# A change to a kernel

A Trainium2 kernel in raw Bass. Each change is traced through the code before it is run; then its result is given, and at the end why.

## The inputs

From the reference program:

~~~python
D_MODEL = 1024
BATCH = 1
SEQ = 512
DEPTH = 1
D_CONV = 1024
CONV_K = 31
D_RNN = 1280
LRU_HEADS = 16
LRU_BLOCK = D_RNN // LRU_HEADS
LRU_CONV_K = 4
LRU_C = 8.0
D_FF = ((int(math.ceil(8 * D_MODEL / 3)) + 255) // 256) * 256
IN_SPLITS = (2 * D_CONV, D_RNN, D_RNN, D_MODEL, D_MODEL)
D_IN = sum(IN_SPLITS)
EPS = 1e-6
D_FF_2 = 2816
N_MOD = 9
GLA_HEADS = 4
GLA_DK = D_MODEL // 2
GLA_DV = D_MODEL
GLA_HK = GLA_DK // GLA_HEADS
GLA_HV = GLA_DV // GLA_HEADS
GLA_RANK = 16
GLA_TAU = 16.0
GLA_CHUNK = 64
FOX_HEADS = 16
FOX_HD = D_MODEL // FOX_HEADS
FOX_W = FOX_HEADS * FOX_HD
Q_BLOCK = 128
SPLITS = (GLA_DK, GLA_DK, GLA_DV, GLA_RANK, GLA_DV, FOX_W, FOX_W, FOX_W, FOX_HEADS, D_MODEL, D_MODEL)
IN_COLS = 2 * GLA_DK + 2 * GLA_DV + GLA_RANK + 3 * FOX_W + FOX_HEADS + 2 * D_MODEL
_drawn_inputs = setup_inputs
def setup_inputs(seed=0):
    out = dict(first_inputs(seed))
    for name, value in second_inputs(seed + 1).items():
        if name != "x":
            out[name + "_2"] = value
    return out
def setup_inputs(seed=0):
    import zlib
    import numpy as np
    out = dict(_drawn_inputs(seed))
    spreads = {}
    factors = {'norm1_g': 4.742,
     'b_in': 2.683,
     'conv_dw_b': 10.443,
     'conv_ln_g': 28.54,
     'conv_ln_b': 29.64,
     'conv_b_out': 20.989,
     'lru_conv_b': 3.307,
     'lru_ba': 29.467,
     'lru_bx': 25.29,
     'norm2_g': 11.569,
     'norm_f_g': 2.668,
     'g_post_2': 3.064,
     'b_a_2': 4.912,
     'b_f_2': 52.408,
     'g_gla_2': 64.879,
     'w_pb_2': 4.3}
    for name, (base, spread) in spreads.items():
        noise = np.random.default_rng([zlib.crc32(name.encode()), seed]).standard_normal(out[name].shape)
        drawn = base * np.exp(spread * noise) if base else spread * noise
        out[name] = __import__('jax').numpy.asarray(drawn.astype(out[name].dtype))
    for name, factor in factors.items():
        out[name] = (out[name] * factor).astype(out[name].dtype)
    return out
~~~

## The kernel

This version passes the check below. Parts that the changes do not touch are left out, as marked.

~~~python
import math
from contextlib import ExitStack
import concourse.bass as bass
from concourse import mybir
F32 = mybir.dt.float32
F32R = mybir.dt.float32r
I32 = mybir.dt.int32
U8 = mybir.dt.uint8
ACT = mybir.ActivationFunctionType
ALU = mybir.AluOpType
AX_X = mybir.AxisListType.X
ds = bass.ds
P = 128
T = 512
D = 1024
KD = D // P
D_RNN = 1280
KR = D_RNN // P
HEADS_LRU, LRU_BLOCK = 16, 80
TAPS, LTAPS = 31, 4
FF = 2816
FA, FB = 12, 10
# ... lines 23 to 27 left out
UNITS = 4 * FOX_HEADS
STEPS = UNITS // 2
RING, SRING, AHEAD = 8, 4, 3
# ... lines 31 to 50 stand in the diff
    order += [("qka", 16, 8), ("low", 2, 0), ("va", 16, 8), ("rv", 64, 32), ("qkb", 32, 16),
              ("pa", 16, 16), ("pb", 16, 8), ("wout", 16, 8)] + seven(3)
    plan, p, t = {}, 0, 0
    for name, panels, tiles in order:
        plan[name] = (p, t, panels, tiles)
        p += panels
        t += tiles
    total = p
# ... lines 59 to 65 stand in the diff
LIES = [("win", 0, 72, 0), ("gates0", 0, 10, 104), ("ga", 0, 16, 72), ("gates1", 0, 10, 122), ("gb", 0, 16, 88),
        ("lruo", 0, 20, 140), ("convo", 0, 8, 114), ("convo", 8, 8, 132)]
X_FINAL = 2 * KD
def is_given(p):
    for name in PRODUCTS:
        first, _, panels, _ = PLAN[name]
# ... lines 72 to 76 left out
def sums_before(p):
    n = 0
    for name in PRODUCTS:
# ... lines 80 to 95 stand in the diff
        first, _, panels, _ = PLAN[name]
        cuts += [c for c in (first, first + panels) if lo < c < hi]
    cuts = sorted(set(cuts))
    return list(zip(cuts, cuts[1:]))
NPANELS = NUNITS - sums_before(NUNITS)
COLS = {}
NCOLS = 0
for _n, _c in [("norm1_g", 8), ("b_in", 52), ("conv_dw_w", TAPS * 8), ("conv_dw_b", 8), ("conv_ln_g", 8),
               ("conv_ln_b", 8), ("conv_b_out", 8), ("lru_conv_w", LTAPS * 10), ("lru_conv_b", 10),
               ("lru_ba", 10), ("lru_bx", 10), ("lru_lambda", 10), ("norm2_g", 8), ("norm_f_g", 8),
               ("c_2", 8), ("b_ada_2", 72), ("g_pre_2", 24), ("g_post_2", 24), ("b_a_2", 4), ("g_gla_2", 8),
               ("b_f_2", 1)]:
# ... lines 108 to 110 left out
FILL_B = {}
_b = 0
for _n, _c in [("xb", 10), ("yb", 10), ("mix", 8), ("ffn1a", FA), ("ffn1b", FB), ("ffn2a", FA), ("ffn2b", FB), ("oa", 8),
               ("merged", 8), ("ffn3a", FA), ("ffn3b", FB)]:
    FILL_B[_n] = _b
# ... lines 116 to 128 left out
def build(nc, stream, ada, xT, cols_d, consts_d, masks_d, wa2_d, out, spill_ga, spill_gb, spill_rv):
    ctx = ExitStack()
    with ctx:
# ... lines 132 to 137 left out
        def sem(name):
            return ctx.enter_context(nc.semaphore(name))
        raw = sb("raw", [P, RING, SOME])
# ... lines 141 to 144 left out
        b_hi = sb("b_hi", [P, FA, T], F32R)
# ... lines 146 to 150 left out
        G_END = S0 + 9 * T
        G = sb("G", [P, G_END])
        sq = sb("sq", [P, 2, T])
        tmp = sb("tmp", [P, 2, T])
# ... lines 155 to 169 left out
        def tiles(at, n):
            return G[:, at:at + n * T].rearrange("p (n t) -> p n t", t=T)
# ... lines 172 to 185 left out
        VA = G[:, 12 * T:20 * T].rearrange("p (n t) -> p n t", t=D)
        B0 = X0 + KD * T
        SIL = tiles(B0 + 8 * T, 2)
        WU, WG, WALL = G[:, B0 + 8 * T:B0 + 9 * T], G[:, B0 + 9 * T:B0 + 10 * T], B0 + 8 * T
        WSUM, WFIRST = sq[:, 0, :], sq[:, 1, 0:H]
        t_hi = nc.alloc_sbuf_tensor_at("t_hi", [P, KD // 2, 4, H], F32R, offset=home["G"] + 4 * B0)
# ... lines 192 to 198 stand in the diff
        ON = G[:, B0 + 9 * T:B0 + 11 * T].rearrange("p (n t) -> p n t", t=GLA_V)
        LT = tiles(B0, 5)
        wa2 = G[0:16, B0 + 5 * T:B0 + 6 * T]
        RESET, LOW = sq[:, 0, :], sq[:, 1, :]
        E2 = [KC, EE]
        ONH = G[:, 0:8 * T].rearrange("p (h t e) -> p h t e", h=GLA_HEADS, e=GLA_V)
# ... lines 205 to 210 left out
        QH = [tiles(8 * T, 4)[:, 0:2, :], tiles(B0 + 4 * T, 4)[:, 0:2, :]]
        KH = [tiles(8 * T, 4)[:, 2:4, :], tiles(B0 + 4 * T, 4)[:, 2:4, :]]
# ... lines 213 to 223 left out
        pair = ctx.enter_context(nc.psum_tensor("bank6", [P, 2 * T], F32))
# ... lines 225 to 234 left out
        raw_landed = [sem(f"raw_landed{i}") for i in range(RING)]
# ... lines 236 to 239 left out
        a_val, a_hi_w, opa = sem("a_val"), sem("a_hi_w"), sem("opa")
        b_val, b_hi_w, opb = sem("b_val"), sem("b_hi_w"), sem("opb")
# ... lines 242 to 286 left out
        t_val, t_hi_w, t_ready = sem("t_val"), sem("t_hi_w"), sem("t_ready")
        w_first, w_free, w_silu, w_prod = sem("w_first"), sem("w_free"), sem("w_silu"), sem("w_prod")
        given_landed = [sem(f"given_landed{i}") for i in range(GIVEN_RING)]
        sums_made, made_out = sem("sums_made"), [sem(f"made_out{i}") for i in range(MADE_RING)]
        oa_t = sem("oa_t")
        ld_v = sem("ld_v")
        class Steps:
            def __init__(self, eng, s):
                self.eng, self.s, self.n, self.i, self.per = eng, s, 0, None, 0
            def next(self, ins):
                self.n += 1
                ins.then_inc(self.s, 1)
                self.eng.wait_ge(self.s, self.n if self.i is None else self.i * self.per + self.n)
# ... lines 300 to 303 left out
            def all(self):
                self.eng.wait_ge(self.s, self.n if self.i is None else self.i * self.per + self.n)
            def begin(self, i, per):
                self.i, self.per, self.at = i, per, self.n
            def end(self, turns):
# ... lines 309 to 311 left out
        def wait_used(eng, name, i, s):
            eng.wait_ge(used, i * per_turn(name)[0] + (PLAN[name][0] + s + 1 + SRING))
# ... lines 314 to 320 left out
        def wait_evac(eng, name, i, j):
            t = tile_no(name, j)
            eng.wait_ge(evac[t % 4], i * per_turn(name)[1] + (t // 4 + 2))
        def bank_of(name, j):
            return bank[tile_no(name, j) % 4]
        def evac_of(name, j):
            return evac[tile_no(name, j) % 4]
        block = ctx.enter_context(nc.Block())
        @block.sync
        def _(sp):
            def load(base, i, s, at=0):
                p = base + s
                sp.wait_ge(lo_done, i * 8 + (p + 1))
                src = stream[p + at] if isinstance(i, int) else stream[ds(i * 8 + (p + at), 1)].rearrange("a p c -> p (a c)")
                sp.dma_start(raw[:, p % RING, :], src).then_inc(raw_landed[p % RING], 16)
            def load_run(base, n, at=0):
                whole = n // 8 * 8 if n >= 16 else 0
                if whole:
                    with sp.Fori(0, whole // 8) as i:
                        for s in range(8):
# ... lines 341 to 383 stand in the diff
                    for s in range(8):
                        load(base, i, s)
                        if s == 0 and mod0 == 0:
                            sp.wait_ge(used, PLAN["mix"][0] + 2 + SRING)
                        sp.wait_ge(ada_used, i * 8 + (8 * mod0 + s + 1))
                        sp.dma_start(ADA[:, s % ADA_SLOTS, :], ada[ds(i * 8 + (8 * mod0 + s), 1)].rearrange(
                            "a p c -> p (a c)")).then_inc(ada_landed[s % ADA_SLOTS], 16)
            a, b = PLAN["gu1a"][0] + 8, PLAN["gu1b"][0] + 8
            for s in ld_x:
                sp.wait_ge(s, 16)
            for name, first, n, lies in LIES:
# ... lines 395 to 413 stand in the diff
                    sp.wait_ge(x_ready, X_FINAL + k + 1)
                else:
                    sp.wait_ge(x_pool, 2 * (k - KD + 3))
                sp.dma_start(out[:, k, :], X[:, k, :]).then_inc(out_done, 16)
            sp.wait_ge(out_done, 16 * KD)
        @block.gpsimd
        def _(pool):
# ... lines 421 to 446 left out
            for norm, stage, K in (("n1", "win", 0), ("ln", "lruo", KR), ("n2", "mix", KD), ("nf", "dn1b", FB),
                                   ("post1", "dn2b", FB), ("post2", "wout", KD), ("post3", "dn3b", FB)):
                if norm == "ln":
                    for k in range(1, KD - 1):
                        to = PLAN[stage][0] + 6 + k // 2 + AHEAD + 1
# ... lines 452 to 454 left out
                elif K:
                    for k in range(1, KD - 1):
                        to = min(PLAN[stage][0] + ((k + 1) * K - 1) // 4 + 1 + AHEAD, NUNITS)
# ... lines 458 to 460 left out
                else:
                    to = PLAN[stage][0] + (AHEAD if at else 0)
# ... lines 463 to 500 left out
        def _(act):
# ... lines 502 to 511 left out
            def tick(name, i, s, n=2):
                for x in range(s, s + n):
                    split(name, i, x + AHEAD)
# ... lines 515 to 526 left out
            def round_a(fill, val, shift=None, name=None):
                between = {0: (0,), 5: (1, 2), 6: (3, 4)} if name in ("qka", "gu3a") else {0: (0,), 5: (1,), 6: (2,), 7: (3,)}
                for k in range(KD):
# ... lines 530 to 532 left out
                    if shift is None:
                        act.activation(a_hi[:, k, :], tmp[:, k % 2, :], ACT.Copy).then_inc(a_hi_w, 1)
                    else:
# ... lines 536 to 543 stand in the diff
                if begun:
                    gates_turn(name, 0, begun)
                with act.Fori(1 if begun else 0, turns) as i:
                    gates_turn(name, i)
# ... lines 548 to 568 stand in the diff
            def gate_hi(name, i, pr, s, beside=None):
                wait_used(act, name, i, 4 + 2 * pr)
                wait_evac(act, name, i, 2 * pr + 1 - 4)
                act.activation(SIL[:, pr, :], bank_of(name, 2 * pr)[:, :], ACT.Silu).then_inc(evac_of(name, 2 * pr), 1)
                tick(name, i, s, 1)
                if beside:
                    beside()
# ... lines 576 to 586 stand in the diff
                turns, g0 = PRODUCTS[name], PAIRS_AT[name]
                sums_at = FILL_B["ffn" + name[2:]] + skip
                def first_product(i, w):
                    wait_used(act, name, i, 8 * w + 7)
                    act.wait_ge(w_free, i * 2 + (g0 + w + 2))
                    act.activation(WFIRST, bank[4 * (w % 2)][:, 0:H], ACT.Copy).then_inc(w_first, 1)
                def silu(i, w):
                    act.wait_ge(w_free, i * 2 + (g0 + w + 3))
                    act.activation(WG, WG, ACT.Silu, scale=-1.0).then_inc(w_silu, 1)
                def hi(i, w):
                    act.wait_ge(w_prod, i * 2 + (g0 + w + 1))
                    act.activation(b_hi[:, ds(i * 2 + (skip + w), 1), :].rearrange("p a t -> p (a t)"), tmp[:, w % 2, :],
                                   ACT.Copy).then_inc(b_hi_w, 1)
                def pair(i, w, before=True):
                    s = 8 * w
                    if before:
                        first_product(i, w - 1)
                    tick(name, i, s, 3)
                    if before:
                        silu(i, w - 1)
                    tick(name, i, s + 3, 1)
                    if before:
                        hi(i, w - 1)
# ... lines 610 to 618 stand in the diff
                silu(turns - 1, 1)
                hi(turns - 1, 1)
            def gates_turn(name, i, begun=0):
                for pr in range(2):
                    wide_tick(name, i, 2 * pr, begun)
                    wait_used(act, name, i, 4 + 2 * pr)
                    wait_evac(act, name, i, 2 * pr + 1 - 4)
                    act.activation(SIL[:, pr, :], bank_of(name, 2 * pr)[:, :], ACT.Silu)\
                       .then_inc(evac_of(name, 2 * pr), 1)
                    wide_tick(name, i, 2 * pr + 1)
                    wait_evac(act, name, i, 2 * pr + 1)
                    act.activation(b_hi[:, ds(i * 2 + pr, 1), :].rearrange("p a t -> p (a t)"), tmp[:, pr, :],
                                   ACT.Copy).then_inc(b_hi_w, 1)
            def ffn_down(name, K, norm, copy):
                for m in range(KD):
                    packed_tick(name, m, K)
                    if copy:
                        wait_used(act, name, 0, ((m + 1) * K - 1) // 4)
                        act.activation(Y[:, m, :], bank_of(name, m)[:, :], ACT.Copy).then_inc(evac_of(name, m), 1)
                    if norm is not None:
                        wait_evac(act, name, 0, m)
# ... lines 640 to 657 stand in the diff
                act.dma_start(X[:, 2 * j:2 * j + 2, :], xT[:, 2 * j:2 * j + 2, :]).then_inc(ld_x[j], 16)
            act.dma_start(consts[:, :, :], consts_d).then_inc(ld_c, 16)
            act.dma_start(cols[:, :], cols_d).then_inc(ld_c, 16)
            act.dma_start(G[:, 0:8 * P], masks_d.rearrange("p a b -> p (a b)")).then_inc(ld_m, 16)
# ... lines 662 to 989 left out
            act.dma_start(GA2[:, 4:8, :], spill_rv[:, 2 * KD + 4:3 * KD, :]).then_inc(ld_g2[1], 16)
            for m in range(KD + 1):
# ... lines 992 to 997 left out
                    act.activation(gb2(m), gb2(m), ACT.Sigmoid).then_inc(gate2, 1)
                if m:
# ... lines 1000 to 1006 stand in the diff
                square(NORM["post2"], m, Y[:, m, :])
                weighted_square(1, m)
            round_a("hf3", 40, lambda k: mods[:, 48 + k:49 + k], "gu3a")
# ... lines 1010 to 1014 left out
            act.activation(sq[:, 0, :], bank[6][:, :], ACT.Copy).then_inc(root_out, 1)
        @block.tensor
        def _(pe):
            def panel(name, i, s, ks, out_ps, ops, first, last, q0=0, done=True, ready=None):
                p = PLAN[name][0] + s
                pe.wait_ge(lo_done, i * per_turn(name)[0] + (p + 1 + RING))
                hi, lo = ops
# ... lines 1022 to 1034 left out
            OPA, OPB = (a_hi, a_lo), (b_hi, b_lo)
# ... lines 1036 to 1074 left out
            def wide_stage(name, ops, ready, fill, turns, later=0, late=False):
                if not later:
                    first_turn(name, ops, ready, fill, late=late)
                with pe.Fori(max(later, 1), turns) as i:
                    wide_turn(name, i, ops, ready, fill)
# ... lines 1080 to 1146 left out
            def products_pair(name, i, w, down):
# ... lines 1148 to 1150 left out
                for q in range(4):
                    k0, k1, first, last = 2 * q, 2 * q + 1, q == 0, q == 3
# ... lines 1153 to 1167 left out
                    pe.wait_ge(lo_done, i * 16 + (p + 1 + RING))
                    if first and w == 0:
                        bank_free(down, 0, 3)
                    products(bank[at + 3][:, lower], p % SRING, 0, t_hi[:, q, 0, :], t_lo[:, q, 0, :], first, last)
                    products(bank[at + 3][:, upper], p % SRING, 1, t_hi[:, q, 1, :], t_lo[:, q, 1, :], False, last)
                    products(bank[at + 1][:, upper], p % SRING, 2, t_hi[:, q, 2, :], t_lo[:, q, 2, :], False, last)
                    products(bank[at + 2][:, lower], p % SRING, 3, a_hi[:, k1, upper], a_lo[:, k1, upper], False, last)\
# ... lines 1175 to 1189 stand in the diff
                    sums_between(0, norm)
                else:
                    sum_up(norm)
            def ffn(n, norm, ada_mods, fill):
                for half, K in (("a", FA), ("b", FB)):
                    name = f"gu{n}{half}"
                    turns = K // 2
                    with_ada = 0 if not ada_mods else (6 if half == "a" else 3)
                    if with_ada:
                        m0 = 0 if half == "a" else 6
# ... lines 1200 to 1211 left out
                    if turns > with_ada:
                        first = 0 if half == "a" and not with_ada else 1
# ... lines 1214 to 1319 left out
                        tile8("gab", i, l - 4, OPA, opa, fill, False)
# ... lines 1321 to 1437 left out
                tile8("wout", 0, m, OPB, opb, FILL_B["merged"], m == 0)
# ... lines 1439 to 1444 left out
        def _(dve):
# ... lines 1446 to 1528 left out
            def cross(b, name, m):
# ... lines 1530 to 1533 left out
                if m:
                    last = m == KD - 1
# ... lines 1536 to 1541 left out
            def turn_values(fill, b, q):
                if q == 0:
                    dve.wait_ge(opa, FILL_A[fill] + KD)
                else:
                    dve.wait_ge(t_ready, 4 * b + q)
                v0, v1 = (T_SRC[:, r * T:(r + 1) * T] for r in range(2))
                out = [T_VAL[:, r * H:(r + 1) * H] for r in range(4)]
                own.next(dve.tensor_tensor(T_SRC.rearrange("p (n t) -> p n t", t=T), a_hi[:, 2 * q:2 * q + 2, :].bitcast(F32),
                                           a_lo[:, 2 * q:2 * q + 2, :].bitcast(F32), ALU.add))
                own.next(dve.tensor_tensor(out[0], v0[:, 0:H], v0[:, H:T], ALU.subtract))
                own.next(dve.tensor_tensor(out[1], v1[:, H:T], v0[:, H:T], ALU.subtract))
                own.next(dve.scalar_tensor_tensor(out=out[2], in0=out[1], scalar=-1.0, in1=v0[:, 0:H], op0=ALU.mult,
                                                  op1=ALU.subtract))
                dve.scalar_tensor_tensor(out=out[3], in0=out[2], scalar=-1.0, in1=v1[:, 0:H], op0=ALU.mult,
                                         op1=ALU.subtract).then_inc(t_val, 1)
                dve.wait_ge(t_val, 4 * b + q + 1)
            def turn_lo(b, q):
# ... lines 1559 to 1572 stand in the diff
                own.next(dve.tensor_tensor(to[2], to[0], tile[2], ALU.add))
                dve.tensor_tensor(to[3], to[2], tile[3], ALU.add).then_inc(sums_made, 1)
                dve.wait_ge(sums_made, t + 1)
            def products_pair(name, i, w, skip):
                at, g0, fill = 4 * (w % 2), PAIRS_AT[name], FILL_B["ffn" + name[2:]]
                halves = lambda v: v.rearrange("p (n t) -> p n t", t=H)
                twice = lambda v: halves(v).to_broadcast([P, 2, H])
                wait_used(dve, name, i, 8 * w + 7)
                dve.wait_ge(w_first, i * 2 + (g0 + w + 1))
                dve.wait_ge(opb, i * 2 + (fill + skip + w))
                u, v, g = (G[:, WALL + a:WALL + c] for a, c in ((0, T), (H, T), (H, 3 * H)))
                last = G[:, WALL + 3 * H:WALL + 4 * H]
                own.next(dve.tensor_tensor(halves(u), halves(bank[at + 1][:, :]), twice(WFIRST), ALU.add))
                own.next(dve.tensor_tensor(halves(WSUM), halves(bank[at + 3][:, :]), twice(v), ALU.add))
                own.next(dve.tensor_tensor(g, bank[at + 2][:, :], WSUM, ALU.add))
                dve.tensor_tensor(last, bank[at + 3][:, 0:H], WSUM[:, H:T], ALU.add).then_inc(w_free, 1)
                dve.wait_ge(w_silu, i * 2 + (g0 + w + 1))
                dve.tensor_tensor(tmp[:, w % 2, :], WU, WG, ALU.mult).then_inc(w_prod, 1)
                dve.wait_ge(b_hi_w, i * 2 + (fill + skip + w + 1))
                b_tile = ds(i * 2 + (skip + w), 1)
                dve.tensor_tensor(b_lo[:, b_tile, :].rearrange("p a t -> p (a t)"), tmp[:, w % 2, :],
                                  b_hi[:, b_tile, :].rearrange("p a t -> p (a t)").bitcast(F32),
                                  ALU.subtract).then_inc(opb, 1)
            PAIR_STEPS = 3
            def products_gates(name, skip):
                turns = PRODUCTS[name]
                with dve.Fori(0, turns) as i:
                    own.begin(i, 2 * PAIR_STEPS)
                    products_pair(name, i, 0, skip)
                    products_pair(name, i, 1, skip)
# ... lines 1603 to 1629 stand in the diff
                       .then_inc(evac_of(name, m), 1)
                    if n == 2:
                        cross(0, name, m)
            def ffn(n, with_ada):
                for half, K in (("a", FA), ("b", FB)):
                    name = f"gu{n}{half}"
                    turns = K // 2
                    ada_turns = 0 if not with_ada else (6 if half == "a" else 3)
                    at = FILL_B[f"ffn{n}{half}"]
                    mod0 = 0 if half == "a" else 6
                    if ada_turns:
# ... lines 1641 to 1658 left out
                        with dve.Fori(1, ada_turns) as i:
                            own.begin(i - 1, 3)
                            ada_turn(i, False)
                            own.end(ada_turns - 1)
                    if turns > ada_turns:
                        if ada_turns:
# ... lines 1665 to 1671 stand in the diff
                    name = f"dn{n}{half}"
                    if n == 1 and half == "b":
                        derive()
                    for m in range(KD):
# ... lines 1676 to 1681 stand in the diff
                        dve.tensor_tensor(acc[:, m, :], acc[:, m, :], bank_of(name, m)[:, :], ALU.add)\
                           .then_inc(evac_of(name, m), 1)
                        if n == 1 and half == "a" and m == 0:
                            modulation(5)
                        if n == 1 and half == "b" and m > 1:
                            add_weighted(-1, m - 1)
                        if n == 2:
                            cross(0, name, m)
                    if n == 1 and half == "b":
                        add_weighted(-1, KD - 1)
            dve.memset(ones[:, :], 1.0).then_inc(vchain, 1)
            own.n += 1
            dve.wait_ge(vchain, 1)
            for s, n in ((lo_done, RING), (used, SRING), (ada_used, ADA_SLOTS), (w_free, 2)):
# ... lines 1696 to 2155 left out
            for m in range(KD + 1):
                if m < KD:
# ... lines 2158 to 2161 left out
                    dve.wait_ge(opb, FILL_B["merged"] + m - 1)
                    dve.tensor_tensor(tmp[:, m % 2, :], bank_of("pb", m)[:, :], gb2(m), ALU.mult)\
                       .then_inc(evac_of("pb", m), 1)
                    wait_evac(dve, "pb", 0, m)
                    dve.tensor_tensor(tmp[:, m % 2, :], tmp[:, m % 2, :], GA2[:, m, :], ALU.add).then_inc(b_val, 1)
                if m:
                    dve.wait_ge(b_hi_w, FILL_B["merged"] + m)
                    dve.tensor_tensor(b_lo[:, m - 1, :], tmp[:, (m - 1) % 2, :], b_hi[:, m - 1, :].bitcast(F32),
# ... lines 2170 to 2175 stand in the diff
            seven_products(3, "hf3")
            norm_stat(NORM["post3"])
            residual(2)
def lay_panels(w):
    import numpy as np
    K, N = w.shape
# ... lines 2182 to 2185 left out
def lay_rows(w):
    K, N = w.shape
# ... lines 2188 to 2191 left out
def alternate(a, b):
    import numpy as np
    K, N = a.shape
    return np.stack([a.reshape(K, N // P, P), b.reshape(K, N // P, P)], 2).reshape(K, 2 * N)
def turns(a, b):
    import numpy as np
    return np.stack([a.reshape(-1, 8, P, SOME), b.reshape(-1, 8, P, SOME)], 1).reshape(-1, P, SOME)
def lay_gates(wa, wx, half):
    import numpy as np
    out = []
    for m in range(5 * half, 5 * half + 5):
        for w in (wa, wx):
            full = np.zeros((D_RNN + 2 * P, P), w.dtype)
            for h in range(HEADS_LRU):
                lo, hi = h * LRU_BLOCK, (h + 1) * LRU_BLOCK
# ... lines 2207 to 2212 left out
def kernel(**inputs):
# ... lines 2214 to 2230 left out
    at = np.cumsum([0, 512, 512, 1024, 16, 1024, 1024, 1024, 1024, 16, 1024, 1024])
# ... lines 2232 to 2246 left out
    given = dict(v)
# ... lines 2248 to 2269 left out
    args = [nc.dram_tensor(f"d_{n}", a.shape, mybir.dt.from_np(a.dtype), kind="ExternalInput").ap() for n, a in arrays.items()]
    args.append(nc.dram_tensor("d_out", (P, KD, T), F32, kind="ExternalOutput").ap())
    args += [nc.dram_tensor(f"spill_{n}", (P, KD, T), F32, kind="Internal").ap() for n in ("ga", "gb")]
    args.append(nc.dram_tensor("spill_rv", (P, 4 * KD, T), F32, kind="Internal").ap())
# ... lines 2274 to 2277 left out
~~~

## The check

Each version is built for the chip and then run in the instruction-level simulator with its race detector on. The run must end, and the outputs must be finite and agree with the reference within bounds. A version can fail by a data race, a semaphore race, a deadlock, NaN or inf, wrong values, a read of memory that it has not written, or a refusal by the build. The simulator fills memory that was never written with NaN and refuses most reads of bytes that still belong to an earlier tile. The race detector takes semaphore waits and drains, with what follows from them, as order. Queue order serves between TensorE's matmuls and transposes, except in the row-tile case below; on another engine it does not order a compute instruction's write after an earlier compute instruction's read, whatever the distance. It also counts as data races, when nothing orders them, two engines on one PSUM bank and 32-partition quadrant, reads included; two matmuls from different row tiles of one tiling mode into one bank and quadrant; and two Pool instructions in which different Q7 cores both read or both write the same 16 partitions, the cores being counted from each operand's start partition. A wait on an engine's compute instruction covers its earlier compute instructions. Most reads of SBUF or PSUM bytes last written under another tensor's name are refused, padding included.

## Change 1, to the kernel above

~~~diff
--- before.py
+++ after.py
@@ -31,20 +31,22 @@
 ADA_SLOTS = 4
 SOME = 4 * P
 H = T // 2
-PRODUCTS = {"wg2b": 5, "wg3b": 5}
-PLAIN_TURNS, MADE_PER_TURN = 2, 4
+PRODUCTS = {"wg2a": 3, "wg2b": 5, "wg3a": 2, "wg3b": 5}
 GIVEN_RING, MADE_RING = 4, 3
 PAIRS_AT = {}
 _w = 0
 for _n, _t in PRODUCTS.items():
     PAIRS_AT[_n] = _w
     _w += 2 * _t
+def plain_turns(n):
+    return FA // 2 - PRODUCTS[f"wg{n}a"]
 def k_panels(K, tiles):
     return -(-K * tiles // 4)
 def make_plan():
     ffn = lambda n: [(f"gu{n}a", 4 * FA, 2 * FA), (f"dn{n}a", k_panels(FA, KD), KD),
                      (f"gu{n}b", 4 * FB, 2 * FB), (f"dn{n}b", k_panels(FB, KD), KD)]
-    seven = lambda n: [(f"gu{n}a", 4 * FA, 2 * FA), (f"dn{n}a", k_panels(FA, KD), KD), (f"wg{n}b", 16 * PRODUCTS[f"wg{n}b"], 0),
+    seven = lambda n: [(f"gu{n}a", 8 * plain_turns(n), 4 * plain_turns(n)), (f"wg{n}a", 16 * PRODUCTS[f"wg{n}a"], 0),
+                       (f"dn{n}a", k_panels(FA, KD), KD), (f"wg{n}b", 16 * PRODUCTS[f"wg{n}b"], 0),
                        (f"dn{n}b", k_panels(FB, KD), KD)]
     order = [("win", 72, 36), ("gates0", 10, 10), ("ga", 16, 8), ("gates1", 10, 10), ("gb", 16, 8),
              ("lruo", k_panels(KR, KD), KD), ("convo", 16, 8), ("mix", 16, 8)] + ffn(1) + seven(2)
@@ -59,7 +61,7 @@
     p, t, panels, tiles = plan["rv"]
     plan["gab"] = (p + 8, t + 4, panels, tiles)
     return plan, total
-PER_TURN = {"rv": (16, 2), "gab": (16, 2), "wg2b": (16, 2), "wg3b": (16, 2)}
+PER_TURN = {"rv": (16, 2), "gab": (16, 2), "wg2a": (16, 2), "wg2b": (16, 2), "wg3a": (16, 2), "wg3b": (16, 2)}
 def per_turn(name):
     return PER_TURN.get(name, (8, 1))
 PLAN, NUNITS = make_plan()
@@ -80,16 +82,24 @@
         first, _, panels, _ = PLAN[name]
         n += min(max(p - first, 0), panels) // 2
     return n
-MADE_IN_ALL = 40
-def made_beside(n, p):
-    s = p - PLAN[f"gu{n}a"][0] - 8 * PLAIN_TURNS
-    turns = FA // 2 - PLAIN_TURNS
-    if s < 8 * turns:
-        return s // 8 * MADE_PER_TURN + s % 8 // 2 if s % 2 else None
-    return turns * MADE_PER_TURN + s - 8 * turns
-def made_out_at(n, m):
-    last = [len([x for x in range(MADE_IN_ALL) if x % MADE_RING == r]) for r in range(MADE_RING)]
-    return 16 * ((n - 2) * last[m % MADE_RING] + m // MADE_RING + 1)
+MADE_AT = [(2, "dn1a", x, 1) for x in range(8, 24)] + [(2, "gu1b", x, 1) for x in range(33, 40, 2)] \
+    + [(2, "dn1b", x, 1) for x in range(1, 16, 2)] + [(2, "gu2a", x, 1) for x in range(17, 24, 2)] \
+    + [(2, "dn2a", x, 2 if x % 3 == 2 else 1) for x in range(24)] \
+    + [(3, "dn2b", x, 1) for x in range(1, 16, 2)] + [(3, "wout", x, 1) for x in range(7, 15)] \
+    + [(3, "gu3a", x, 1) for x in range(17, 32, 2)] + [(3, "dn3a", x, 2 if x % 3 == 2 else 1) for x in range(24)]
+MADE, _count = [], {2: 0, 3: 0}
+for _n, _stage, _x, _many in MADE_AT:
+    for _ in range(_many):
+        MADE.append((_n, _count[_n], _stage, _x))
+        _count[_n] += 1
+assert all(_count[n] == 8 * (PRODUCTS[f"wg{n}a"] + PRODUCTS[f"wg{n}b"]) for n in (2, 3))
+MADE_LATE = ("gu2a", "dn2a", "gu3a", "dn3a")
+def made_beside(stage, x):
+    return [t for t, (_, _, at, s) in enumerate(MADE) if at == stage and s == x]
+def made_index(n, m):
+    return next(t for t, (block, k, _, _) in enumerate(MADE) if (block, k) == (n, m))
+def made_out_at(t):
+    return 16 * (t // MADE_RING + 1)
 def runs_of(lo, hi):
     cuts = [lo, hi]
     for name in PRODUCTS:
@@ -192,7 +202,15 @@
         t_lo = nc.alloc_sbuf_tensor_at("t_lo", [P, KD // 2, 4, H], F32R, offset=home["G"] + 4 * 8 * T)
         T_SRC, T_VAL = G[:, 0:2 * T], G[:, 2 * T:4 * T]
         GIVEN = tiles(16 * T, GIVEN_RING)
-        MADE = [sq[:, 0, :], sq[:, 1, :], G[:, B0 + 10 * T:B0 + 11 * T]]
+        MADE_EARLY, MADE_BESIDE = tiles(B0, MADE_RING), [sq[:, 0, :], sq[:, 1, :], G[:, B0 + 10 * T:B0 + 11 * T]]
+        def made_place(t):
+            late = MADE[t][2] in MADE_LATE
+            return MADE_BESIDE[t % MADE_RING] if late else MADE_EARLY[:, t % MADE_RING, :]
+        def made_home(n, m):
+            if n == 2:
+                return spill_rv[:, m, :] if m < 24 else spill_ga[:, m - 24, :] if m < 32 else spill_rv[:, m - 32, :]
+            return spill_gb[:, m, :] if m < 8 else spill_ga[:, m - 8, :] if m < 16 else spill_rv[:, m - 16, :] \
+                if m < 48 else spill_ga[:, m - 48, :]
         BC, KC, EE, EB, KQ, AD = (G[:, B0 + i * T:B0 + (i + 1) * T] for i in range(6))
         QX = G[:, B0 + 6 * T:B0 + 6 * T + 6 * P]
         AO = G[:, B0 + 6 * T + 6 * P:B0 + 6 * T + 12 * P]
@@ -341,43 +359,47 @@
                             load(base, i, s, at)
                 for s in range(whole, n):
                     load(base + s, 0, 0, at)
-            def halves_of(n, i, s):
-                first = PLAN[f"wg{n}b"][0]
+            def load_beside(stage, lo, hi):
+                for p in range(lo, hi):
+                    load(p, 0, 0, -sums_before(p))
+                    for t in made_beside(stage, p - PLAN[stage][0]):
+                        given_load(t)
+            def halves_of(name, i, s):
+                first = PLAN[name][0]
                 at, c = first - sums_before(first) + s % 4 // 2 * 4 + s // 4 * 2, s % 2 * 2 * P
                 if isinstance(i, int):
                     at += 8 * i
                     return stream[at:at + 2, :, c:c + 2 * P].rearrange("a p c -> p a c")
                 return stream[ds(i * 8 + at, 2), :, c:c + 2 * P].rearrange("a p c -> p a c")
-            def given_load(n, m):
-                t = MADE_IN_ALL * (n - 2) + m
-                if m >= GIVEN_RING:
+            def given_load(t):
+                n, m = MADE[t][:2]
+                if t >= GIVEN_RING:
                     sp.wait_ge(sums_made, t - GIVEN_RING + 1)
-                sp.dma_start(GIVEN[:, m % GIVEN_RING, :].rearrange("p (a c) -> p a c", c=2 * P), halves_of(n, m // 8, m % 8))\
-                  .then_inc(given_landed[m % GIVEN_RING], 16)
-            def products_turn(n, i):
-                base = PLAN[f"wg{n}b"][0]
+                if MADE[t][2] == "wout":
+                    sp.wait_ge(opb, FILL_B["merged"] + KD)
+                first = 8 * PRODUCTS[f"wg{n}a"]
+                name, k = (f"wg{n}a", m) if m < first else (f"wg{n}b", m - first)
+                sp.dma_start(GIVEN[:, t % GIVEN_RING, :].rearrange("p (a c) -> p a c", c=2 * P), halves_of(name, k // 8, k % 8))\
+                  .then_inc(given_landed[t % GIVEN_RING], 16)
+            def products_turn(name, i, sums):
+                base = PLAN[name][0]
                 for s in range(8):
                     p = base + 2 * s
                     sp.wait_ge(lo_done, i * 16 + (p + 1))
-                    sp.dma_start(raw[:, p % RING, :].rearrange("p (a c) -> p a c", c=2 * P), halves_of(n, i, s))\
+                    sp.dma_start(raw[:, p % RING, :].rearrange("p (a c) -> p a c", c=2 * P), halves_of(name, i, s))\
                       .then_inc(raw_landed[p % RING], 16)
                     p += 1
-                    if isinstance(i, int) and i == 0:
-                        m = s
-                        sp.wait_ge(made_out[m % MADE_RING], made_out_at(n, m))
                     sp.wait_ge(lo_done, i * 16 + (p + 1))
-                    if isinstance(i, int):
-                        sums = spill_rv[:, s, :] if i == 0 else spill_ga[:, s, :]
-                    else:
-                        sums = spill_rv[:, ds(i * 8 + s, 1), :].rearrange("p a t -> p (a t)")
-                    sp.dma_start(raw[:, p % RING, :], sums).then_inc(raw_landed[p % RING], 16)
-            def products_run(n):
-                products_turn(n, 0)
-                for m in range(MADE_IN_ALL - MADE_RING, MADE_IN_ALL):
-                    sp.wait_ge(made_out[m % MADE_RING], made_out_at(n, m))
-                with sp.Fori(1, 4) as i:
-                    products_turn(n, i)
-                products_turn(n, 4)
+                    sp.dma_start(raw[:, p % RING, :], sums(s)).then_inc(raw_landed[p % RING], 16)
+            def products_run(name):
+                n, k0 = int(name[2]), 0 if name[3] == "a" else 8 * PRODUCTS[name[:3] + "a"]
+                static = 1 if k0 else PRODUCTS[name]
+                for i in range(PRODUCTS[name]):
+                    if i < 2:
+                        last = made_index(n, k0 + (8 if i == 0 else 8 * PRODUCTS[name]) - 1)
+                        for t in range(last - MADE_RING + 1, last + 1):
+                            sp.wait_ge(made_out[t % MADE_RING], made_out_at(t))
+                    products_turn(name, i, lambda s: made_home(n, k0 + 8 * i + s))
             def ada_run(gu, mod0, turns):
                 base = PLAN[gu][0] + 8
                 with sp.Fori(0, turns) as i:
@@ -395,19 +417,21 @@
                 load_run(PLAN[name][0] + first, n, lies - PLAN[name][0] - first)
             load_run(PLAN["mix"][0], a - PLAN["mix"][0])
             ada_run("gu1a", 0, 6)
-            load_run(a + 48, b - a - 48)
+            load_beside("dn1a", a + 48, b - 8)
+            load_run(b - 8, 8)
             ada_run("gu1b", 6, 3)
             at = b + 24
-            for n in (2, 3):
-                first = PLAN[f"gu{n}a"][0] + 8 * PLAIN_TURNS
-                load_run(at, first - at, -sums_before(at))
-                for p in range(first, PLAN[f"wg{n}b"][0]):
-                    load(p, 0, 0, -sums_before(p))
-                    to = made_beside(n, p)
-                    if to is not None:
-                        given_load(n, to)
-                products_run(n)
-                at = PLAN[f"dn{n}b"][0]
+            for stage, n in (("gu1b", 1), ("dn1b", 1), ("gu2a", 2), ("wg2a", 2), ("dn2a", 2), ("wg2b", 2), ("dn2b", 2),
+                             ("wout", 3), ("gu3a", 3), ("wg3a", 3), ("dn3a", 3), ("wg3b", 3)):
+                first, _, panels, _ = PLAN[stage]
+                if stage == "wout":
+                    load_run(at, first - at, -sums_before(at))
+                    at = first
+                if stage in PRODUCTS:
+                    products_run(stage)
+                else:
+                    load_beside(stage, max(at, first), first + panels)
+                at = first + panels
             load_run(at, NUNITS - at, -sums_before(at))
             for k in (0, 1, 2, 6, 3, 4, 7, 5):
                 if k < KD - 2:
@@ -536,8 +560,9 @@
                         value = tmp[:, k % 2, :] if name == "gu2a" else bank[4][:, :]
                         act.activation(a_hi[:, k, :], value, ACT.Identity, bias=shift(k)).then_inc(a_hi_w, 1)
             def packed_tick(name, m, K):
-                lo, hi = -(-m * K // 4), -(-(m + 1) * K // 4)
-                tick(name, 0, lo, hi - lo)
+                for x in range(-(-m * K // 4), -(-(m + 1) * K // 4)):
+                    tick(name, 0, x, 1)
+                    made_store(name, x)
             def wide_tick(name, i, j, begun=0):
                 tick(name, i, *((begun, 5 - begun) if j == 0 else (4 + j, 1)))
             def ffn_gates(name, turns, begun=0):
@@ -548,21 +573,22 @@
             def turn_hi(b, q):
                 act.wait_ge(t_val, 4 * b + q + 1)
                 act.activation(t_hi[:, q, :, :], T_VAL.rearrange("p (n t) -> p n t", t=H), ACT.Copy).then_inc(t_hi_w, 1)
-            def made_store(n, m):
-                t = MADE_IN_ALL * (n - 2) + m
-                act.wait_ge(sums_made, t + 1)
-                to = spill_rv[:, m, :] if m < 32 else spill_ga[:, m - 32, :]
-                act.dma_start(to, MADE[m % MADE_RING]).then_inc(made_out[m % MADE_RING], 16)
+            def made_store(stage, x):
+                for t in made_beside(stage, x):
+                    act.wait_ge(sums_made, t + 1)
+                    act.dma_start(made_home(*MADE[t][:2]), made_place(t)).then_inc(made_out[t % MADE_RING], 16)
             def made_turn(n, i):
-                name, b, m0 = f"gu{n}a", n - 2, (i - PLAIN_TURNS) * MADE_PER_TURN
+                name, b = f"gu{n}a", n - 2
                 if i == 1:
                     turn_hi(b, 0)
                 for x in range(5):
                     tick(name, i, x, 1)
-                    if i >= PLAIN_TURNS and x:
-                        made_store(n, m0 + x - 1)
-                if i < 4:
-                    turn_hi(b, i)
+                    if x:
+                        made_store(name, 8 * i + 2 * x - 1)
+                    if i == 1 and x == 2:
+                        turn_hi(b, 1)
+                if i < 3:
+                    turn_hi(b, i + 1)
                 gate_hi(name, i, 0, 5)
                 tick(name, i, 6, 1)
                 gate_hi(name, i, 1, 7)
@@ -576,11 +602,11 @@
                 wait_evac(act, name, i, 2 * pr + 1)
                 act.activation(b_hi[:, 2 * i + pr, :], tmp[:, pr, :], ACT.Copy).then_inc(b_hi_w, 1)
             def made_down(n):
-                name, m0 = f"dn{n}a", (FA // 2 - PLAIN_TURNS) * MADE_PER_TURN
+                name = f"dn{n}a"
                 for m in range(KD):
                     for x in range(m * FA // 4, (m + 1) * FA // 4):
                         tick(name, 0, x, 1)
-                        made_store(n, m0 + x)
+                        made_store(name, x)
                     wait_used(act, name, 0, ((m + 1) * FA - 1) // 4)
                     act.activation(Y[:, m, :], bank_of(name, m)[:, :], ACT.Copy).then_inc(evac_of(name, m), 1)
             def products_gates(name, skip):
@@ -610,9 +636,10 @@
                     tick(name, i, s + 4, 4)
                 pair(0, 0, False)
                 pair(0, 1)
-                with act.Fori(1, turns - 1) as i:
-                    pair(i, 0)
-                    pair(i, 1)
+                if turns > 2:
+                    with act.Fori(1, turns - 1) as i:
+                        pair(i, 0)
+                        pair(i, 1)
                 pair(turns - 1, 0)
                 pair(turns - 1, 1)
                 first_product(turns - 1, 1)
@@ -640,18 +667,37 @@
                         square(norm, m, (X if norm in (NORM["n2"], NORM["nf"]) else Y)[:, m, :])
                     if norm in (NORM["nf"], NORM["post1"]):
                         weighted_square(-1 if norm == NORM["nf"] else 0, m)
+            def gates_silu(name, i, pr):
+                wait_used(act, name, i, 4 + 2 * pr)
+                wait_evac(act, name, i, 2 * pr + 1 - 4)
+                act.activation(SIL[:, pr, :], bank_of(name, 2 * pr)[:, :], ACT.Silu).then_inc(evac_of(name, 2 * pr), 1)
+            def gates_hi_b(name, i, pr):
+                wait_evac(act, name, i, 2 * pr + 1)
+                act.activation(b_hi[:, 2 * i + pr, :], tmp[:, pr, :], ACT.Copy).then_inc(b_hi_w, 1)
             def ffn(n, norm):
                 if n == 1:
                     ffn_gates("gu1a", FA // 2, 4)
                     ffn_down("dn1a", FA, None, False)
-                    ffn_gates("gu1b", FB // 2)
+                    ffn_gates("gu1b", FB // 2 - 1)
+                    for x in range(4):
+                        tick("gu1b", 4, 5 * (x > 0) + max(x - 1, 0), 1 if x else 5)
+                        made_store("gu1b", 33 + 2 * x)
+                        if x % 2:
+                            gates_hi_b("gu1b", 4, x // 2)
+                        else:
+                            gates_silu("gu1b", 4, x // 2)
                 else:
                     gates_turn(f"gu{n}a", 0, 5 if n == 3 else 4)
-                    for i in range(1, FA // 2):
+                    for i in range(1, plain_turns(n)):
                         made_turn(n, i)
+                    end = max(t for t, (_, _, stage, _) in enumerate(MADE) if stage == f"gu{n}a") + 1
+                    for t in range(end - MADE_RING, end):
+                        act.wait_ge(made_out[t % MADE_RING], made_out_at(t))
+                    products_gates(f"wg{n}a", 2 * plain_turns(n))
                     made_down(n)
-                    for r in range(MADE_RING):
-                        act.wait_ge(made_out[r], made_out_at(n, MADE_IN_ALL - MADE_RING + (r - MADE_IN_ALL) % MADE_RING))
+                    last = made_index(n, 8 * (PRODUCTS[f"wg{n}a"] + PRODUCTS[f"wg{n}b"]) - 1)
+                    for t in range(last - MADE_RING + 1, last + 1):
+                        act.wait_ge(made_out[t % MADE_RING], made_out_at(t))
                     products_gates(f"wg{n}b", 0)
                 ffn_down(f"dn{n}b", FB, norm, False)
             for j in range(4):
@@ -1000,7 +1046,9 @@
                     act.wait_ge(b_val, KD + m)
                     act.activation(b_hi[:, m - 1, :], tmp[:, (m - 1) % 2, :], ACT.Copy).then_inc(b_hi_w, 1)
             for m in range(KD):
-                tick("wout", 0, 2 * m)
+                for x in (2 * m, 2 * m + 1):
+                    tick("wout", 0, x, 1)
+                    made_store("wout", x)
                 wait_used(act, "wout", 0, 2 * m + 1)
                 act.activation(Y[:, m, :], bank_of("wout", m)[:, :], ACT.Copy).then_inc(evac_of("wout", m), 1)
                 wait_evac(act, "wout", 0, m)
@@ -1175,15 +1223,13 @@
                         .then_inc(used, 1)
             def seven_products(n, norm, fill):
                 for half, K in (("a", FA), ("b", FB)):
-                    down = f"dn{n}{half}"
+                    name, down = f"wg{n}{half}", f"dn{n}{half}"
                     if half == "a":
-                        wide_stage(f"gu{n}a", OPA, opa, fill, FA // 2, late=n == 3)
-                    else:
-                        name = f"wg{n}b"
-                        with pe.Fori(0, PRODUCTS[name]) as i:
-                            products_pair(name, i, 0, down)
-                            products_pair(name, i, 1, down)
-                        pe.wait_ge(w_free, PAIRS_AT[name] + 2 * PRODUCTS[name] + 1)
+                        wide_stage(f"gu{n}a", OPA, opa, fill, plain_turns(n), late=n == 3)
+                    with pe.Fori(0, PRODUCTS[name]) as i:
+                        products_pair(name, i, 0, down)
+                        products_pair(name, i, 1, down)
+                    pe.wait_ge(w_free, PAIRS_AT[name] + 2 * PRODUCTS[name] + 1)
                     for m in range(KD):
                         tile_packed(down, m, K, OPB, opb, FILL_B[f"ffn{n}{half}"])
                 if n == 2:
@@ -1559,14 +1605,16 @@
                 dve.wait_ge(t_hi_w, 4 * b + q + 1)
                 dve.tensor_tensor(t_lo[:, q, :, :], T_VAL.rearrange("p (n t) -> p n t", t=H), t_hi[:, q, :, :].bitcast(F32),
                                   ALU.subtract).then_inc(t_ready, 1)
-            def panel_sums(n, m):
-                t = MADE_IN_ALL * (n - 2) + m
-                given, sums = GIVEN[:, m % GIVEN_RING, :], MADE[m % MADE_RING]
+            def panel_sums(stage, x):
+                for t in made_beside(stage, x):
+                    panel_sum(t)
+            def panel_sum(t):
+                given, sums = GIVEN[:, t % GIVEN_RING, :], made_place(t)
                 tile = [given[:, r * P:(r + 1) * P] for r in range(4)]
                 to = [sums[:, r * P:(r + 1) * P] for r in range(4)]
-                dve.wait_ge(given_landed[m % GIVEN_RING], 16 * (t // GIVEN_RING + 1))
-                if m >= MADE_RING:
-                    dve.wait_ge(made_out[m % MADE_RING], made_out_at(n, m - MADE_RING))
+                dve.wait_ge(given_landed[t % GIVEN_RING], 16 * (t // GIVEN_RING + 1))
+                if t >= MADE_RING:
+                    dve.wait_ge(made_out[t % MADE_RING], made_out_at(t - MADE_RING))
                 own.next(dve.tensor_tensor(sums[:, 0:2 * P].rearrange("p (n t) -> p n t", t=P),
                                            given[:, P:3 * P].rearrange("p (n t) -> p n t", t=P),
                                            given[:, 0:P].rearrange("p (n t) -> p n t", t=P).to_broadcast([P, 2, P]), ALU.add))
@@ -1603,27 +1651,40 @@
                     own.end(turns)
             def seven_products(n, fill):
                 a, b, at = f"gu{n}a", n - 2, FILL_B[f"ffn{n}a"]
+                late = next(t for t, (_, _, stage, _) in enumerate(MADE) if stage == a)
+                for t in range(late - MADE_RING, late):
+                    dve.wait_ge(made_out[t % MADE_RING], made_out_at(t))
                 turn_values(fill, b, 0)
                 gate_pair(a, 0, 0, at)
                 gate_pair(a, 0, 1, at)
                 turn_lo(b, 0)
-                for i in range(1, FA // 2):
-                    for x in range(MADE_PER_TURN if i >= PLAIN_TURNS else 0):
-                        panel_sums(n, (i - PLAIN_TURNS) * MADE_PER_TURN + x)
-                    if i < 4:
-                        turn_values(fill, b, i)
+                for i in range(1, plain_turns(n)):
+                    for x in range(8):
+                        panel_sums(a, 8 * i + x)
+                    if i == 1:
+                        turn_values(fill, b, 1)
+                        turn_lo(b, 1)
+                    if i < 3:
+                        turn_values(fill, b, i + 1)
                     gate_pair(a, i, 0, at)
-                    if i < 4:
-                        turn_lo(b, i)
+                    if i < 3:
+                        turn_lo(b, i + 1)
                     gate_pair(a, i, 1, at)
-                for m in range((FA // 2 - PLAIN_TURNS) * MADE_PER_TURN, MADE_IN_ALL):
-                    panel_sums(n, m)
-                for r in range(MADE_RING):
-                    dve.wait_ge(made_out[r], made_out_at(n, MADE_IN_ALL - MADE_RING + (r - MADE_IN_ALL) % MADE_RING))
+                end = max(t for t, (_, _, stage, _) in enumerate(MADE) if stage == a) + 1
+                for t in range(end - MADE_RING, end):
+                    dve.wait_ge(made_out[t % MADE_RING], made_out_at(t))
+                products_gates(f"wg{n}a", 2 * plain_turns(n))
+                for x in range(k_panels(FA, KD)):
+                    panel_sums(f"dn{n}a", x)
+                last = made_index(n, 8 * (PRODUCTS[f"wg{n}a"] + PRODUCTS[f"wg{n}b"]) - 1)
+                for t in range(last - MADE_RING + 1, last + 1):
+                    dve.wait_ge(made_out[t % MADE_RING], made_out_at(t))
                 products_gates(f"wg{n}b", 0)
                 filled["b"] = FILL_B[f"ffn{n}b"] + FB
                 name = f"dn{n}b"
                 for m in range(KD):
+                    for x in range(-(-m * FB // 4), -(-(m + 1) * FB // 4)):
+                        panel_sums(name, x)
                     wait_evac(dve, f"dn{n}a", 0, m)
                     wait_used(dve, name, 0, ((m + 1) * FB - 1) // 4)
                     dve.tensor_tensor(Y[:, m, :], Y[:, m, :], bank_of(name, m)[:, :], ALU.add)\
@@ -1665,7 +1726,9 @@
                             gate_pair(name, ada_turns, 0, at)
                             modulation(ada_turns - 1)
                             gate_pair(name, ada_turns, 1, at)
-                        with dve.Fori(ada_turns + (1 if ada_turns else 0), turns) as i:
+                        for i in range(ada_turns + (1 if ada_turns else 0), turns):
+                            for x in range(8):
+                                panel_sums(name, 8 * i + x)
                             for pr in range(2):
                                 gate_pair(name, i, pr, at)
                     filled["b"] = at + K
@@ -1676,6 +1739,8 @@
                         if n > 1 and half == "a":
                             break
                         acc = X if n == 1 else Y
+                        for x in range(-(-m * K // 4), -(-(m + 1) * K // 4)):
+                            panel_sums(name, x)
                         if n > 1:
                             wait_evac(dve, f"dn{n}a", 0, m)
                         wait_used(dve, name, 0, ((m + 1) * K - 1) // 4)
@@ -2170,6 +2235,8 @@
                                       ALU.subtract).then_inc(opb, 1)
             filled["a"], filled["b"] = FILL_A["ob"] + KD, FILL_B["merged"] + KD
             for m in range(KD):
+                panel_sums("wout", 2 * m)
+                panel_sums("wout", 2 * m + 1)
                 cross(1, "wout", m)
             roots(1, NORM["post2"])
             next_block(1, "hf3")
~~~

### Trace

1. Hunks in order.
- Constants: PRODUCTS gains wg2a (3 turns) and wg3a (2). The new MADE table has a global index t. PER_TURN is extended.
- Places: MADE_EARLY is `tiles(B0, MADE_RING)`, G[B0..B0+3T]. MADE_BESIDE is sq0, sq1 and G[B0+10T..]. made_home picks a slot in spill_rv, spill_ga or spill_gb.
- sync: load_beside, given_load(t), products_run unrolled, and a new stage walk.
- scalar: packed_tick stores sums, made_turn is reordered, the last turn of gu1b is static, two product runs per block, and wout stores sums.
- tensor: a product loop in both halves.
- vector: panel_sums inside dn1a, gu1b, dn1b, gu2a, dn2a, dn2b, wout, gu3a and dn3a, with made_out waits at the start of seven_products and before each product run.

2. Counts. Block 2: dn1a 16 (t 0-15), gu1b 4 (16-19), dn1b 8 (20-27), gu2a 4 (28-31), dn2a 24+8=32 (32-63). The sum is 64 = 8*(3+5). Block 3: dn2b 8 (64-71), wout 8 (72-79), gu3a 8 (80-87), dn3a 32 (88-119). The sum is 56 = 8*(2+5). The assert holds. Tile counts of gu2a (12) and gu3a (16) stay multiples of 4, so bank numbering is kept.

3. Sync walk. `a + 48` is dn1a panel 8 and `b - 8` is gu1b panel 0, so x runs 8..23, as the table needs. ada_run then reaches gu1b panel 32, and `max(at, first)` starts there; 33, 35, 37 and 39 get their given loads. Nothing is skipped or doubled.

4. Can the static gu1b turn deadlock? Vector makes t=16..19 before its gate_pair. t=19 needs made_out of t=16, which scalar stores after ticks 0..4. Tick 4 splits panel 7 of the turn, and sync loads panel 39 before given_load(19). The ticks need only panel 3 used, into banks evacuated in turn 3. No cycle. The later ticks 5, 6, 7 with silu/hi alternate as gates_turn did.

5. T values. Vector makes q=0 in turn 0, q=1 and 2 in turn 1, q=3 in turn 2. Scalar does turn_hi 0 at the start of turn 1, 1 after x==2, 2 after x==4, and 3 in turn 2. `turn_values(2)` waits t_ready 4b+2, given by turn_lo(1), which waits for turn_hi(1). All four exist before wg2a. The wait inside the tensor products_pair is in left-out lines.

6. Product runs. wg2a has skip 6 and fills b tiles 6..11; wg3a has skip 8 and fills 8..11. PAIRS_AT is 0, 6, 16, 20. The tensor wait for wg2a is w_free 0+6+1=7, which from the initial 2 means five pairs free, so banks 0-3 of the last w=0 are free. With turns=2 the Fori is skipped and pairs (0,0), (0,1), (1,0), (1,1) remain. SIL read before WALL is written: the opb wait for tile 6 covers the last gate_pair. sq0/sq1: both engines wait made_out for t=29..31 before wg2a.

7. DRAM homes. m=32..55 of block 2 reuse spill_rv 0..23. Those bytes were read for wg2a, and scalar has ticked every wg2a panel before dn2a. Block 3: spill_gb 0-7, spill_ga 0-7, spill_rv 0-31, then spill_ga again after wg3a has read it. sync waits for t=7 and 23, 31 and 63, 71 and 79, 87 and 119, three rings each. These close. Whether the second mixer touches spill_gb is in left-out lines.

8. GIVEN (16T..20T) overlaps VA (12T..20T). The wout loads wait `opb` for merged+KD. At that time sync has loaded wout panels 0..7, while scalar's last merged copies need none beyond them. No deadlock, and VA's consumers precede.

9. MADE_EARLY lifetime. Who waits for the stores that read it? Within the ring, `panel_sum(t)` waits made_out of t-3. At the end of dn1b, t=25..27 are outstanding; seven_products waits `for t in range(late - MADE_RING, late)` with late=28, before `turn_values`, and scalar's t_hi write follows t_val. For block 3, late=80 covers 77..79 from wout before t_hi is rewritten. Both ends close.

10. The third end is dn2b, t=64..71. Sum 71 waits for store 68. Stores 69, 70, 71 read slots 0, 1, 2, which is all of G[B0..B0+3T]. Scalar issues them in `packed_tick` by `act.dma_start(made_home(...), made_place(t)).then_inc(made_out[...], 16)`. The next wait on made_out comes at wout, `panel_sum(72)` for t=69, then 73 for 70 and 74 for 71. Does the whole second mixer lie between? The order is dn2b, qka, low, va, rv, qkb, pa, pb, wout, so yes.

11. Does the mixer write those bytes? `BC, KC, EE, ... = G[:, B0 + i * T:...]` places BC, KC and EE on exactly the three slots, and `LT = tiles(B0, 5)` covers them also. These are working tiles, written anew in the mixer. Could a left-out line wait on made_out there? The old kernel drained made_out before wg2b and had no store in dn2b, and `made_out_at` changed from two arguments to one, so an unchanged call would not work. No printed hunk adds a wait there either.

12. Could another wait order the stores? sums_made orders only the start of the store. Scalar's later instructions wait for its issue, not its end. The Trainium skill's DMA page says completion is not FIFO per issuing engine and that only the full 16 on a DMA's own semaphore shows it has landed. The mixer's waits on other DMAs therefore do not prove that 69..71 have finished reading SBUF. Elapsed time is long, but time is not an order.

13. Is t_hi a hazard at dn2b itself? The last wg2b pair's `wait_used(dve, name, i, 8 * w + 7)` shows the tensor engine done with it before MADE_EARLY is written. Closed.

14. Weighing: counts, ring order, homes and the static turn hold. The unclosed place is the end of dn2b: stores t=69..71 read G[B0..B0+3T] while the mixer's first writes to BC, KC, EE or LT come with no made_out wait between. Values would probably survive, since the DMAs are short, but a detector that works by waits would report the pair. The remaining doubt is whether an unseen mixer line orders it. Forecast: a data race on SBUF.

Verdict before the run: it fails with a data race (chance of passing: 36 in 100).

### Result

The version passed the check. It also gave the right result on a Trainium2 chip.

## Why change 1 passed

A near version failed with a data race:

~~~text
RaceCondition: Single-core race (core 0)
WRITE(t_hi_69) without proper synchronization with prior op READ(G_56) that updates made_out0 to 160, but this WRITE only waited on made_out0 >= 144. The prior op is SDMA packets on HWDGE queue of Activation (qActDynamicHW) engines 0,1,2,3,4,5,6,7,8,9,10,11,12,13,14,15 (#44 on engine 0).
Prior Instruction I-4723 : ACT DMACopy wait:S[sums_made]>=28 out=[dt.float32@spill_ga_set+1536:[[4096, 128], [1, 512]]] in=[dt.float32@G_56_set+14640:[[20272, 128], [1, 512]]] queue=qActDynamicHW mode=Copy oob_is_err=True cce_op=AluOpType.bypass single_packet=False ant_dge_precooked=True  update:S[made_out0]+=16
[cut]
~~~

From that version to this one (the hunks that bear on the fault; 7 others are left out):

~~~diff
--- before.py
+++ after.py
@@ -1649,4 +1652,7 @@
             def seven_products(n, fill):
                 a, b, at = f"gu{n}a", n - 2, FILL_B[f"ffn{n}a"]
+                late = next(t for t, (_, _, stage, _) in enumerate(MADE) if stage == a)
+                for t in range(late - MADE_RING, late):
+                    dve.wait_ge(made_out[t % MADE_RING], made_out_at(t))
                 turn_values(fill, b, 0)
                 gate_pair(a, 0, 0, at)
~~~

The easiest place to break is the handover of `MADE_EARLY = tiles(B0, MADE_RING)` to `t_hi`, allocated at `offset=home["G"] + 4 * B0`. The stores by `act.dma_start(made_home(...), made_place(t))` still read those bytes after scalar has moved on.

The near version's message names this pair. `sums_made>=28` and `made_out0` to 160 both give t=27: slot 0, and 16*(27//3+1)=160. Its target `spill_ga_set+1536` is tile 27-24=3. The `t_hi` write had waited only for `made_out0 >= 144`, which is t=24. The store of t=27 was the last from that `MADE_EARLY` slot. In the printed version the next sum that waits for it is t=30, made in turn 2 of gu2a, after `t_hi`'s first write.

This version takes `late`=28 in block 2 and waits for t=25, 26, 27 on vector before `turn_values`. Scalar's `turn_hi` waits `t_val`, so `t_hi` inherits made_out0 >= 160. Block 3 has `late`=80 and covers t=77..79.

The `end` waits guard the next handover, of the two `sq` places to `WSUM` and `WFIRST`; the third place, G from B0+10T, lies past `WG` and is not among the bytes that `products_pair` uses. No message tests them (not run).

The rule comes from the message and the check's description: before a compute instruction overwrites the source of a store issued by scalar, as here, the store's read must be covered by its completion count or by what follows from another wait. For t=69..71 of dn2b the covering order is not printed; likely a wait in the mixer supplies it.

The trace in hindsight. Step 12 went wrong. It took "completion is not FIFO per issuing engine" to mean that no wait on another DMA could cover stores 69..71. The page's example is a later k=1 DMA against an earlier k=16 one. It also says that each engine's semaphore increment lands only after every earlier write from that engine, across its queues, and that a 128-partition tile has k=16. The printed `made_home` and `made_place` tiles have 128 partitions, so a full count on a later k=16 transfer on the same queue does cover them.

Steps 11 and 14 then turned the lack of a printed `made_out` wait into a race, though the first mixer write to those bytes and its waits were never traced. Only a missing wait was shown, not a racing pair. Step 9 had examined the real near fault and closed it correctly with the `late` loop. The counts in steps 2, 4, 6 and 7 hold on recount.

To carry over. When DMA stores from a small ring are moved next to a region's reuse, check that the last store of each slot is covered before the first overwrite. Count a full completion of a later DMA on the same queue using all 16 engines as cover before calling a missing direct wait a race.
